# A change to a kernel

A Trainium2 kernel in Tile for eight cores. Each change is traced through the code before it is run; then its result is given, and at the end why.

## The inputs

From the reference program:

~~~python
D_MODEL = 1024
BATCH = 1
SEQ = 1024
DEPTH = 2
DEC_BATCH = 1
DEC_SEQ = 256
PAST_LEN = 128
N_MIXERS = 2
N_ATTN_LAYERS = (DEPTH + 1) // 2
N_SSM_LAYERS = DEPTH // 2
GROUP_PATTERNS = ((128, 1), (512, 4), (2048, 16))
N_ATT_GROUPS = len(GROUP_PATTERNS)
HEADS_PER_GROUP = 16
HEAD_DIM = 64
ATT_WIDTH = HEADS_PER_GROUP * HEAD_DIM
ATT_IN_COLS = N_ATT_GROUPS * 3 * ATT_WIDTH + ATT_WIDTH
ROPE_THETA = 10000.0
SSM_WIDTH = D_MODEL
SSM_GROUP = 16
SSM_GROUPS = SSM_WIDTH // SSM_GROUP
SSM_STATE = 64
SSM_CHUNK = 128
DT_MIN = 0.001
DT_MAX = 0.1
NORM_EPS = 1e-6
kernel_name = "hybrid_dilated_attn_s5_encoder"
~~~

The reference program's inputs, by name, type and shape, before any split over the cores:

~~~text
x_prompt: bfloat16 [1, 1024, 1024]
x_sample: bfloat16 [1, 256, 1024]
attn_norm: bfloat16 [1, 1024]
attn_w_in: bfloat16 [1, 1024, 10240]
attn_w_out: bfloat16 [1, 1024, 1024]
ssm_norm: bfloat16 [1, 1024]
ssm_w_in: bfloat16 [1, 1024, 2048]
ssm_a_re: bfloat16 [1, 2, 64, 64]
ssm_a_im: bfloat16 [1, 2, 64, 64]
ssm_log_step: bfloat16 [1, 2, 64]
ssm_b_re: bfloat16 [1, 2, 64, 64, 16]
ssm_b_im: bfloat16 [1, 2, 64, 64, 16]
ssm_c_re: bfloat16 [1, 2, 64, 16, 64]
ssm_c_im: bfloat16 [1, 2, 64, 16, 64]
ssm_d: bfloat16 [1, 1024]
ssm_w_glu: bfloat16 [1, 1024, 1024]
ssm_b_glu: bfloat16 [1, 1024]
ssm_w_out: bfloat16 [1, 1024, 1024]
final_norm: bfloat16 [1024]
~~~

## The kernel

This version passes the check below. Parts that the changes do not touch are left out, as marked.

~~~python
import math
import numpy as np
import concourse.bass as bass
import concourse.tile as tile
from concourse import mybir
F32 = mybir.dt.float32
BF = mybir.dt.bfloat16
H = mybir.dt.float16
AF = mybir.ActivationFunctionType
ALU = mybir.AluOpType
X = mybir.AxisListType.X
D = 1024
KC = 8
TP, TS = 1024, 256
T = TP + TS
NEG = -1.0e30
ALL8 = ("core_a", "core_b", "hbm")
GROUPS = [list(range(8))]
ET = mybir.EngineType
EPS = 1e-6
def input_shard_spec():
    g = (None, None, ALL8)
    return {
        "x_prompt": (None, ALL8, None),
        "x_sample": (None, ALL8, None),
        "ssm_a_re": g + (None,),
        "ssm_a_im": g + (None,),
        "ssm_log_step": g,
        "ssm_b_re": g + (None, None),
        "ssm_b_im": g + (None, None),
        "ssm_c_re": g + (None, None),
        "ssm_c_im": g + (None, None),
        "ssm_d": (None, ALL8),
    }
class Seg:
    def __init__(self, seq, g):
        self.seq, self.g = seq, g
        self.off = 0 if seq == 0 else TP
        self.S = TP if seq == 0 else TS
        self.dil = (1, 4, 16)[g]
        self.L = self.S // self.dil
        self.banded = self.L >= 128
        if self.banded:
            self.nt = self.L // 128
            self.cols = [(c, t) for c in range(self.dil) for t in range(self.nt)]
            self.vt = []
            for c in range(self.dil):
                b = [0] + list(range(64, self.L, 128)) + [self.L]
                self.vt += [(c, b[i], b[i + 1]) for i in range(len(b) - 1)]
            self.w = min(256, self.L)
            if self.nt == 2:
                self.w = 192
        else:
            self.cols = list(range(self.S // 128))
            self.vt = [(j, 0, 128) for j in self.cols]
            self.w = 128
        self.ncol = len(self.cols)
    def toks(self, ap, c, lo, hi):
        if self.banded:
            return ap[:, self.dil * lo + c:self.dil * (hi - 1) + c + 1:self.dil]
        st = self.ncol
        return ap[:, st * lo + c:st * (hi - 1) + c + 1:st]
    def q(self, ap, col):
        if self.banded:
            c, t = self.cols[col]
            return self.toks(ap, c, 128 * t, 128 * t + 128)
        return self.toks(ap, col, 0, 128)
    def win(self, col):
        if self.banded:
            c, t = self.cols[col]
            lo, hi = max(0, 128 * t - 64), min(self.L, 128 * t + 192)
            return lo, hi, lo - (128 * t - 64)
        return 0, 128, 256 if self.L == 64 else 384
    def k(self, ap, col):
        lo, hi, _ = self.win(col)
        return self.toks(ap, self.cols[col][0] if self.banded else col, lo, hi)
    def blocks(self, col):
        if not self.banded:
            return [(0, 128, col)]
        c, t = self.cols[col]
        lo, hi, _ = self.win(col)
        mid = 128 * t + 64
        base = c * (self.nt + 1)
        return [(0, mid - lo, base + t), (mid - lo, hi - mid, base + t + 1)]
SEGS = {(s, g): Seg(s, g) for s in range(2) for g in range(3)}
def consts():
    c = {}
    inv = 10000.0 ** (-np.arange(0, 64, 2, dtype=np.float64) / 64)
    inv = inv.astype(np.float32)
    ang = np.arange(TP, dtype=np.float32)[:, None] * inv[None, :]
    cs = np.tile(np.concatenate([np.cos(ang).T[:, :512], np.sin(ang).T[:, :512], np.cos(ang).T[:, 512:], np.sin(ang).T[:, 512:]], 1), (4, 1))
    c["cs"] = cs
    p = np.arange(128)[:, None]
    k = np.arange(256)[None, :] - p
    band = np.where((k >= 0) & (k <= 128), 0.0, NEG)
    q = np.arange(128)
    b64 = np.where(q[:, None] % 2 == q[None] % 2, 0.0, NEG)
    b16 = np.where(q[:, None] % 8 == q[None] % 8, 0.0, NEG)
    c["mask"] = np.concatenate([band, b64, b16], 1)
    gf = [np.arange(n)[None, :] // d == p for n, d in ((512, 4), (1024, 8), (256, 2))]
    c["gf"] = np.concatenate(gf, 1)
    ms = [p % d == np.arange(d)[None] for d in (4, 8, 2)]
    c["ms"] = np.concatenate(ms, 1)
    E = np.zeros((128, 8, 240))
    for g in range(8):
        for cc in range(16):
            E[16 * g + cc, g, 112 + cc] = 1
    c["E"] = E.reshape(128, -1)
    nv = np.zeros((2, 17))
    nv[0, :8] = np.arange(7, -1, -1)
    nv[1, :8] = np.arange(8)
    nv[0, 8:] = np.arange(9)
    nv[1, 8:] = np.arange(8, -1, -1)
    kv = np.concatenate([np.arange(128), np.arange(32)])
    sg = np.ones((128, 1))
    sg[:64, 0] = -1
    c["f32s"] = np.concatenate([np.tile(nv.reshape(1, -1), (128, 1)), np.tile(kv[None], (128, 1)), sg,
                                np.full((128, 1), np.pi / 2), np.full((128, 1), EPS)], 1)
    c["bo"] = p % 32 == q[None] % 32
    c["id"] = np.eye(128)
    c["d16"] = np.arange(16)[:, None] == np.arange(128)[None] % 16
    return c
DBG = None
def kernel(tc, ins, outs):
    import ml_dtypes
    nc = tc.nc
    V, A, G, PE, SP = nc.vector, nc.scalar, nc.gpsimd, nc.tensor, nc.sync
    C = consts()
    I32 = mybir.dt.int32
    def dbg(name, t, shape, dt):
        if DBG is not None:
            d = nc.dram_tensor("dbg_" + name, list(shape), dt)
            SP.dma_start(out=d[:], in_=t)
    def load_const(pool, name, dt, q=SP):
        a = C[name].astype({BF: ml_dtypes.bfloat16, H: np.float16, F32: np.float32}[dt])
        t = pool.tile(list(a.shape), dt, name="k_" + name)
        q.dma_start(out=t[:], in_=nc.inline_tensor(a, name="c_" + name)[:, :])
        return t
    def rsqrt(pool, y, x, shape, nm):
        t = pool.tile(shape, F32, name="rt" + nm)[:]
        A.activation(out=y, in_=x, func=AF.Abs_reciprocal_sqrt, scale=1.0 / D, bias=epst)
        V.tensor_scalar(out=x, in0=x, scalar1=1.0 / D, scalar2=EPS, op0=ALU.mult, op1=ALU.add)
        V.tensor_tensor(out=t, in0=y, in1=y, op=ALU.mult)
        V.scalar_tensor_tensor(out=t, in0=t, scalar=-0.5, in1=x, op0=ALU.mult, op1=ALU.mult)
        V.scalar_tensor_tensor(out=y, in0=t, scalar=1.5, in1=y, op0=ALU.add, op1=ALU.mult)
    def tt(e, out, in0, in1, op=ALU.mult):
        e.tensor_tensor(out=out, in0=in0, in1=in1, op=op)
    MAGIC = 12582912.0
    DG = 16
    pid = SP.partition_id()
    from contextlib import ExitStack
    with ExitStack() as es:
        K = es.enter_context(tc.sbuf_pool(name="keep", bufs=1))
        B = es.enter_context(tc.sbuf_pool(name="big", bufs=1))
        xo = K.tile([128, D], BF, name="xo")
        xos = K.tile([32, D], BF, name="xos")
        idb = K.tile([128, 128], BF, name="idb")
        idh = K.tile([128, 128], H, name="idh")
        gTb = K.tile([128, 3, KC], BF, name="gTb")
        gT = K.tile([128, 3, KC], F32, name="gT")
        g1, g2 = gT[:, 0], gT[:, 1]
        fs = K.tile([128, 197], F32, name="fs")
        nvv = fs[:, 0:34].rearrange("p (d n) -> p d n", d=2)
        kv, sgn, hpi, epst = fs[:, 34:194], fs[:, 194:195], fs[:, 195:196], fs[:, 196:197]
        yT = K.tile([128, 8, 160], BF, name="yT")
        yAll = K.tile([128, 8, 160], BF, name="yAll")
        bg = K.tile([128, KC], F32, name="bg")
        zer = K.tile([128, 512], H, name="zer")
        ones = K.tile([128, 128], BF, name="ones")
        def load_vec(i, nm):
            with nc.allow_non_contiguous_dma(reason="small"):
                SP.dma_start(out=gTb[:, i], in_=ins[nm][0, :].rearrange("(k p) -> p k", p=128))
        def cdram(name, dt):
            a = C[name].astype({BF: ml_dtypes.bfloat16, H: np.float16, F32: np.float32}[dt])
            return nc.inline_tensor(a, name="c_" + name)[:, :]
        Wb = K.tile([128, DG, 128], BF, name="Wb")
        Wb2 = K.tile([128, DG, 128], BF, name="Wb2")
        Wc = K.tile([128, DG, 9, 16], BF, name="Wc")
        Wc2 = K.tile([128, DG, 9, 16], BF, name="Wc2")
        M0 = K.tile([128, 8, 128], BF, name="M0")
        ck = K.tile([128, DG, 160], BF, name="ck")
        sk = K.tile([128, DG, 160], BF, name="sk")
        rho = K.tile([128, DG], F32, name="rho")
        xTp = B.tile([128, KC, TP], H, name="xTp", tag="a")
        xTs = B.tile([128, KC, TS], H, name="xTs", tag="a2")
        QK = B.tile([128, 8, T], H, name="QK", tag="b")
        Wall = B.tile([128, KC, 10, 128], BF, name="Wall", tag="c")
        PO = {}
        off = 0
        for key, S_ in SEGS.items():
            PO[key] = (off, S_.ncol, S_.w)
            off += 2 * S_.ncol * S_.w
        Pall = B.tile([128, off], H, name="Pall", tag="p")
        R = B.tile([128, 8192], H, name="R", tag="r")
        def P(s, g):
            o, n, w = PO[s, g]
            return Pall[:, o:o + 2 * n * w].rearrange("p (h n w) -> p h n w", h=2, n=n)
        wsrc = ins["attn_w_in"][0].rearrange("(k p) n -> p k n", p=128)
        QG = {("q", 0): 0, ("q", 1): 1, ("k", 0): 2, ("k", 1): 3, ("q", 2): 4, ("k", 2): 5,
              ("v", 0): 6, ("v", 1): 7, ("v", 2): 8, "z": 9}
        def load_slots(lo, hi):
            for key, i in QG.items():
                if lo <= i < hi:
                    base = 9 * D if key == "z" else (3 * key[1] + "qkv".index(key[0])) * D
                    SP.dma_start(out=Wall[:, :, i, :], in_=wsrc[:, :, bass.ds(pid * 128 + base, 128)])
        def a2a(dst, src):
            with tc.collective(replica_groups=GROUPS, shared_outs=[dst[:]], sems=1) as cc:
                inc = cc.remote_dma_broadcast_einops(dst[:], src[:], remote_sem=cc.sems[0], rearrange="R p S c -> S p R c")
                cc.wait_inc(cc.sems[0], inc, acquire=[dst[:]])
        def load_wt(name, lo, hi, tag):
            t = B.tile([128, KC, hi - lo], BF, name=f"w_{name}{lo}", tag=tag)
            SP.dma_start(out=t[:], in_=ins[name][0].rearrange("(k p) n -> p k n", p=128)[:, :, lo:hi])
            return t
        LW = {}
        def tail_loads():
            LW["wz"] = load_wt("ssm_w_in", D, 2 * D, "b")
            LW["wo"] = load_wt("attn_w_out", 0, D, "a")
            LW["wi"] = load_wt("ssm_w_in", 0, D, "c")
            Ec = LW["Ec"] = B.tile([128, 1920], BF, name="Ec", tag="a2")
            SP.dma_start(out=Ec[:], in_=cdram("E", BF))
        def exchange_y():
            a2a(yAll, yT)
            LW["w2"] = load_wt("ssm_w_out", 0, D, "r")
            wg = LW["wg"] = B.tile([128, KC, D], BF, name="wg", tag="p")
            G.tensor_copy(out=wg[:, 0, 0:1], in_=yAll[:, 0, 0:1])
            SP.dma_start(out=wg[:], in_=ins["ssm_w_glu"][0].rearrange("(k p) n -> p k n", p=128))
        PS = es.enter_context(tc.psum_pool(name="ps1", bufs=1))
        def mm_tile(nm="mm", dt=F32, n=512):
            return PS.tile([128, n], dt, name=nm, tag="mm", bufs=3)
        def st_tile(nm, shape, dt):
            return PS.tile(shape, dt, name=nm, tag="st", bufs=1)
        with tc.sbuf_pool(name="mid", bufs=1) as CT, tc.sbuf_pool(name="att", bufs=1) as AT:
            araw = CT.tile([16, 4, 64], BF, name="araw")
            lsb = CT.tile([128, DG], BF, name="lsb")
            xm = CT.tile([128, KC, 160], H, name="xm", tag="xm")
            Bs = CT.tile([128, 2, DG, 16], BF, name="Bs")
            dT16 = CT.tile([16, 8], BF, name="dT16")
            d16 = CT.tile([16, 128], F32, name="d16")
            cr = CT.tile([128, 2, 3, 64], BF, name="craw")
            mask = AT.tile([128, 512], BF, name="mask")
            gf = AT.tile([128, 1792], BF, name="gf")
            ms = AT.tile([128, 14], F32, name="ms")
            def pall(o, n, dt):
                w = n * (2 if dt in (F32, I32) else 1)
                v = Pall[:, o:o + w]
                return v if dt == H else v.bitcast(dt)
            wvs = []
            def repack(slots, act=False):
                wv = AT.tile([128, KC, 2, 128], BF, name="wv", bufs=2)
                for gg_ in range(2):
                    for hh_ in range(2):
                        c0 = 64 * gg_ + 32 * hh_
                        (A.copy if act else V.tensor_copy)(
                            out=wv[:, :, :, c0:c0 + 32],
                            in_=Wall[:, :, slots[gg_], 64 * hh_:64 * hh_ + 64].rearrange("p k (f c) -> p k f c", f=2))
                wvs.append(wv)
            man = tc.manual_schedule(engines={ET.PE, ET.DVE, ET.Activation, ET.Pool, ET.SP})
            man.__enter__()
            SP.dma_start(out=xo[:], in_=ins["x_prompt"][0])
            SP.dma_start(out=xos[:], in_=ins["x_sample"][0])
            SP.dma_start(out=fs[:], in_=cdram("f32s", F32))
            SP.dma_start(out=idb[:], in_=cdram("id", BF))
            load_vec(0, "attn_norm")
            load_slots(0, 2)
            for i, nm in ((0, "ssm_a_re"), (2, "ssm_a_im")):
                SP.dma_start(out=araw[:, i, :], in_=ins[nm][0].rearrange("d g p -> (d g) p"))
            SP.dma_start(out=lsb[:], in_=ins["ssm_log_step"][0].rearrange("d g -> (d g)").partition_broadcast(128))
            junk, xs, xss = pall(7168, D, BF), pall(5120, D, H), pall(6144, D, H)[0:32]
            ss = CT.tile([128, 2], F32, name="ss")
            rr = CT.tile([128, 2], F32, name="rr")
# ... lines 271 to 286 left out
            for kk in range(2):
# ... lines 288 to 292 left out
                for i in range(4):
# ... lines 294 to 296 left out
                    else:
                        V.tensor_scalar(out=xm[:, k, :], in0=ps[:, 160 * i:160 * i + 160], scalar1=g1[:, k:k + 1], scalar2=None, op0=ALU.mult)
            with tc.collective(replica_groups=GROUPS, shared_outs=[xTp[:], xTs[:]], sems=3) as cc:
                xp4 = xTp[:].rearrange("p k (r t) -> p k r t", t=128)
                xs4 = xTs[:].rearrange("p k (r t) -> p k r t", t=32)
                incs = []
                for i, (dst, src) in enumerate(((xp4[:, 0:4], xm[:, 0:4, 0:128]), (xp4[:, 4:8], xm[:, 4:8, 0:128]), (xs4, xm[:, :, 128:160]))):
                    incs.append(cc.remote_dma_broadcast_einops(dst, src, remote_sem=cc.sems[i], repeat="R p k t -> S p k R t"))
                for i, dst in enumerate((xp4[:, 0:4], xp4[:, 4:8], xs4)):
                    cc.wait_inc(cc.sems[i], incs[i], acquire=[dst])
            G.memset(R[:, 0:1], 0.0)
            G.memset(mask[:, 0:1], 0.0)
            G.memset(Wall[:, 0, 2:10, 0], 0.0)
            G.memset(gf[:, 0:1], 0.0)
            SP.dma_start(out=R[:, 0:2048], in_=cdram("cs", H))
            load_slots(2, 4)
            load_slots(4, 6)
            SP.dma_start(out=mask[:], in_=cdram("mask", BF))
            load_slots(6, 8)
            with nc.allow_non_contiguous_dma(reason="small"):
                for i, (a_, b_) in enumerate((("ssm_b_re", "ssm_b_im"), ("ssm_b_im", "ssm_b_re"))):
                    for hh, nm in enumerate((a_, b_)):
                        SP.dma_start(out=Bs[64 * hh:64 * hh + 64, i], in_=ins[nm][0].rearrange("d g p c -> p (d g) c"))
                SP.dma_start(out=dT16[:], in_=ins["ssm_d"][0].rearrange("(g c) -> c g", c=16))
            for d in range(2):
                for i, nm in enumerate(("ssm_c_re", "ssm_c_im", "ssm_c_re")):
                    SP.dma_start(out=cr[:, d, i, :], in_=ins[nm][0, d].rearrange("g c p -> (g c) p"))
            SP.dma_start(out=d16[:], in_=cdram("d16", F32))
            load_slots(8, 10)
            load_vec(1, "ssm_norm")
            load_vec(2, "ssm_b_glu")
            SP.dma_start(out=gf[:], in_=cdram("gf", BF))
            SP.dma_start(out=ms[:], in_=cdram("ms", F32))
            repack((0, 1))
            for i in (0, 2):
                V.tensor_copy(out=araw[:, i + 1, :], in_=araw[:, i, :])
            are = CT.tile([128, DG], F32, name="are")
            aim = CT.tile([128, DG], F32, name="aim")
            for i, t in enumerate((are, aim)):
                ps = st_tile("pa", [128, 16], BF)
                PE.transpose(ps[:], araw[:, 2 * i:2 * i + 2, :].rearrange("p a b -> p (a b)"), idb[0:16, 0:16])
                V.tensor_copy(out=t[:], in_=ps[:])
            dt_ = CT.tile([128, DG], F32, name="dt")
            A.activation(out=dt_[:], in_=lsb[:], func=AF.Exp)
            ldr = CT.tile([128, DG], F32, name="ldr")
            tt(V, ldr[:], are[:], dt_[:])
            ldi = CT.tile([128, DG], F32, name="ldi")
            tt(V, ldi[:], aim[:], dt_[:])
            def frac(dst, src, shape, nm, t=None, e=V):
                if t is None:
                    t = CT.tile(shape, F32, name="fr" + nm)[:]
                e.tensor_scalar(out=t, in0=src, scalar1=MAGIC, scalar2=-MAGIC, op0=ALU.add, op1=ALU.add)
                tt(e, dst, src, t, ALU.subtract)
            turns = CT.tile([128, DG], F32, name="turns")
            V.tensor_scalar(out=turns[:], in0=ldi[:], scalar1=1.0 / (2 * math.pi), scalar2=None, op0=ALU.mult)
            frac(turns[:], turns[:], [128, DG], "a")
            turn8 = CT.tile([128, DG], F32, name="turn8")
            V.tensor_scalar(out=turn8[:], in0=turns[:], scalar1=8.0, scalar2=None, op0=ALU.mult)
            frac(turn8[:], turn8[:], [128, DG], "b")
            TW = 6.283185
            def trig(dst_c, dst_s, arg, shape, nm, t, e=V):
                frac(arg, arg, shape, nm, t, e)
                A.activation(out=dst_s, in_=arg, func=AF.Sin, scale=TW)
                A.activation(out=arg, in_=arg, func=AF.Abs)
                A.activation(out=dst_c, in_=arg, func=AF.Sin, scale=-TW, bias=hpi)
            pw_m = CT.tile([128, DG, 17], F32, name="pw_m", tag="u2")
            pw_a = CT.tile([128, DG, 17], F32, name="pw_a", tag="u1")
# ... lines 364 to 369 left out
            pr = CT.tile([128, DG, 17], F32, name="pr")
            pi = CT.tile([128, DG, 17], F32, name="pi")
            trig(pr[:], pi[:], pw_a[:], [128, DG, 17], "p", pall(0, 272, F32).rearrange("p (g k) -> p g k", k=17))
            t1 = CT.tile([128, DG], F32, name="t1")
            t2 = CT.tile([128, DG], F32, name="t2")
            den = CT.tile([128, DG], F32, name="den")
# ... lines 376 to 385 left out
            def chirp(d):
                karg, t, d8 = kargs[d]
                V.tensor_scalar(out=t, in0=karg, scalar1=MAGIC, scalar2=-MAGIC, op0=ALU.add, op1=ALU.add)
                tt(G, karg, karg, t, ALU.subtract)
                A.activation(out=sk[:, d8], in_=karg, func=AF.Sin, scale=TW)
                A.activation(out=karg, in_=karg, func=AF.Abs)
                A.activation(out=ck[:, d8], in_=karg, func=AF.Sin, scale=-TW, bias=hpi)
            chirp(0)
            repack((2, 3), True)
            BLK = ((0, 512), (512, 512), (1024, 256))
            last = {"n": 0}
            def xk(k, o, n):
                return xTp[:, k, o:o + n] if o < TP else xTs[:, k, o - TP:o - TP + n]
# ... lines 399 to 414 left out
            def proj(pt, wv, f, o, n, ks):
                for k in ks:
                    PE.matmul(pt[:, 0:n], wv[:, k, f, :], xk(k, o, n), start=(k == 0), stop=(k == KC - 1))
            def proj_rope(wv, outs_):
                for o, n in BLK:
                    for f in range(2):
                        pt = mm_tile()
                        for k in range(KC):
                            PE.matmul(pt[:, 0:n], wv[:, k, f, :], xk(k, o, n), start=(k == 0), stop=(k == KC - 1))
                            if k < KC - 1:
                                yield n
                        rope(f, pt, o, n, outs_)
                        yield n
            nat = AT.tile([128, 3, 10, 2, 2], F32, name="nat")
            stA = AT.tile([128, 80], F32, name="stA")
            stB = AT.tile([128, 3, 80], BF, name="stB")
            stD = AT.tile([128, 2, 80], F32, name="stD")
            SO = {(0, 1): (0, 32, 8), (0, 2): (32, 64, 8), (1, 1): (64, 72, 2), (1, 2): (72, 80, 2)}
            def stv(t, s, g):
                a, b, n = SO[s, g]
                return t[..., a:b].rearrange("p (q h c) -> p q h c", h=2, c=n)
            def stat(s, g, col, q, h):
                if g == 0:
                    return nat[:, 0, 8 * s + col, q, h:h + 1]
                return stv(stA[:], s, g)[:, q, h, col:col + 1]
            scb = [PS.tile([128, 2, 256], F32, name="sc", tag="sc", bufs=4) for _ in range(4)]
            def quad(tiles):
                todo = []
                last["q"] = last.get("q", 1) ^ 1
                for f in range(2):
                    for i, (s, g, h, col) in enumerate(tiles):
                        S_ = SEGS[s, g]
# ... lines 447 to 462 left out
            VT = {}
            def values(g):
                for s in range(2):
                    S_ = SEGS[s, g]
                    nv = len(S_.vt)
                    vt = AT.tile([128, nv, 128], H, name=f"V{s}{g}")
# ... lines 469 to 472 left out
                    for lst, m in ((full, 128), (half, 64)):
                        for b0 in range(0, len(lst), 4):
                            part = lst[b0:b0 + 4]
                            ps = mm_tile()
                            for jj, i in enumerate(part):
                                for k in range(KC):
                                    PE.matmul(ps[0:m, jj * 128:(jj + 1) * 128], S_.toks(x_[:, k, :], *S_.vt[i]),
# ... lines 480 to 489 left out
            sz = AT.tile([128, T], H, name="sz")
            def gate():
                for o, n in BLK:
                    ps = mm_tile()
                    for k in range(KC):
                        PE.matmul(ps[:, 0:n], Wall[:, k, 9, :], xk(k, o, n), start=(k == 0), stop=(k == KC - 1))
                        yield n
                    A.activation(out=sz[:, o:o + n], in_=ps[:, 0:n], func=AF.Tanh, scale=0.5)
                    V.scalar_tensor_tensor(out=sz[:, o:o + n], in0=sz[:, o:o + n], scalar=1.0, in1=ps[:, 0:n], op0=ALU.add, op1=ALU.mult)
            def advance(gen, cols):
                n = 0
                while n < cols:
                    c = next(gen, None)
                    if c is None:
                        return
                    n += c
            ALL = 10 ** 9
            qa = [(0, 0, 128)]
            p3 = [mm_tile() for _ in range(3)]
            for ks in (range(4), range(4, 8)):
                for pt, f, o in zip(p3, (0, 1, 0), (0, 0, 512)):
                    proj(pt, wvs[0], f, o, 512, ks)
            rope(0, p3[0], 0, 512, qa)
# ... lines 513 to 524 left out
            nr = CT.tile([128, DG], F32, name="nr")
            ni = CT.tile([128, DG], F32, name="ni")
# ... lines 527 to 529 left out
            fr = CT.tile([128, DG], F32, name="fr")
            fi = CT.tile([128, DG], F32, name="fi")
# ... lines 532 to 542 left out
            repack((4, 5), True)
            from itertools import chain
            sh = [128, DG, 16]
            def bc(t):
                return t[:].unsqueeze(2).to_broadcast(sh)
            Bb1 = CT.tile(sh, F32, name="Bb1")
            Bb2 = CT.tile(sh, F32, name="Bb2")
            u1 = CT.tile(sh, F32, name="u1", tag="u1")
            u2 = CT.tile(sh, F32, name="u2", tag="u2")
# ... lines 552 to 557 left out
            Bbb = CT.tile(sh, BF, name="Bbb")
            G.tensor_copy(out=Bbb[:], in_=Bb1[:])
            Cs = CT.tile([128, 2, DG, 16], F32, name="Cs")
# ... lines 561 to 563 left out
                    def ctr(d=d, i=i):
                        ps = st_tile("pc", [128, 128], BF)
                        PE.transpose(ps[:], cr[:, d, i:i + 2, :].rearrange("p a b -> p (a b)"), idb[:])
                        A.activation(func=AF.Copy, out=Cs[:, i, 8 * d:8 * d + 8, :], in_=ps[:].rearrange("p (g c) -> p g c", c=16))
# ... lines 568 to 571 left out
            def power_tables():
                y2_ = CT.tile([128, DG, 8], F32, name="y2_")
                G.tensor_scalar(out=y2_[:], in0=pi[:, :, 0:8], scalar1=sgn, scalar2=None, op0=ALU.mult)
                x1_ = CT.tile([128, DG, 9], F32, name="x1_")
                G.tensor_scalar(out=x1_[:], in0=pr[:, :, 8:17], scalar1=sgn, scalar2=-1.0, op0=ALU.mult, op1=ALU.mult)
                s4, s5 = [128, 4, 8, 16], [128, 4, 9, 16]
                for q in range(4):
                    d4 = slice(4 * q, 4 * q + 4)
                    wt = CT.tile(s5, F32, name="wt", tag="wt")[:, :, 0:8]
                    wu = CT.tile(s5, F32, name="wu", tag="wu")[:, :, 0:8]
                    wtb = CT.tile([128, 4, 128], BF, name=f"wtb{q}")
# ... lines 583 to 585 left out
                    def tr(d4=d4, wtb=wtb):
                        ps = st_tile("pw", [128, 512], BF)
                        for i in range(4):
                            PE.transpose(ps[:, 128 * i:128 * i + 128], wtb[:, i, :], idb[:])
                        pv4 = ps[:].rearrange("p (g x) -> p g x", x=128)
                        A.activation(func=AF.Copy, out=Wb[:, d4, :], in_=pv4)
                        G.tensor_copy(out=Wb2[:, d4, 0:64], in_=Wb[:, d4, 64:128])
                        G.tensor_scalar(out=Wb2[:, d4, 64:128], in0=Wb[:, d4, 0:64], scalar1=-1.0, scalar2=None, op0=ALU.mult)
                    midt.append(tr)
                    vt_ = CT.tile(s5, F32, name="vt_", tag="wt")
                    vu = CT.tile(s5, F32, name="vu", tag="wu")
# ... lines 597 to 610 left out
            dTf = CT.tile([16, 8], F32, name="dTf")
            V.tensor_copy(out=dTf[:], in_=dT16[:])
            Kc = CT.tile([16, 8, 240], BF, name="Kc", tag="xm")
            k0 = CT.tile([16, 8, 16], F32, name="k0")
# ... lines 615 to 643 left out
            GF = {(0, 1): (0, 4, 0), (0, 2): (512, 8, 4), (1, 1): (1536, 2, 12), (1, 2): (1536, 2, 12)}
            F = R[:, 0:3840].rearrange("p (g t) -> p g t", g=3)
            def weights():
# ... lines 647 to 651 left out
                for s in range(2):
                    nT = 8 if s == 0 else 2
                    for g in (1, 2):
# ... lines 655 to 664 left out
                        tmp = AT.tile([128, 32, 8], F32, name="fwt", bufs=2)[:, 0:4 * nT, 0:nd]
# ... lines 666 to 668 left out
                bmin = AT.tile([128, 10, 2], F32, name="bmin")
                tt(V, bmin[:], nat[:, 0, :, 0, :], nat[:, 1, :, 0, :], ALU.min)
                tt(V, bmin[:], bmin[:], nat[:, 2, :, 0, :], ALU.min)
                ef = AT.tile([128, 3, 10, 2], F32, name="ef")
# ... lines 673 to 676 left out
                dd = AT.tile([128, 3, 10, 2], F32, name="dd")
                tt(V, dd[:], ef[:], nat[:, :, :, 1, :])
                den = AT.tile([128, 10, 2], F32, name="den_")
# ... lines 680 to 682 left out
                fh = AT.tile([128, 3, 10, 2], H, name="fh")
# ... lines 684 to 687 left out
                fl += [[(g, t) for g in range(3)] for t in (8, 9)]
                for k, lst in enumerate(fl):
                    ps = OB["F"][:] if k % 2 else st_tile("F", [128, 512], F32)[:]
                    for n, (g, t) in enumerate(lst):
                        for h in range(2):
                            PE.matmul(ps[64 * h:64 * h + 64, 128 * n:128 * n + 128], fh[:, g, t, h:h + 1].to_broadcast([128, 64]), idh[:],
# ... lines 694 to 725 left out
            def zero_bank(b_):
                PE.matmul(b_, zer[:, 0:128], zer[:], start=True, stop=False, skip_group_check=True)
            OB = {}
# ... lines 729 to 745 left out
            for s, g in ((0, 0), (0, 1), (1, 0), (1, 1), (1, 2), (0, 2)):
                    S_ = SEGS[s, g]
# ... lines 748 to 751 left out
            def flip(i):
                s, g, m, part = batches[i]
                ps = scb[i % 2][:].rearrange("p a b -> p (a b)").bitcast(H).rearrange("p (a h q) -> p a h q", a=4, h=2)
                for jj, (col, co, w, vi) in enumerate(part):
                    for h in range(2):
                        PE.transpose(ps[0:m, jj, h, :], P(s, g)[:, h, col, co:co + w], idh[:])
                PT = AT.tile([128, 4, 2, 128], H, name="PT", bufs=3)
# ... lines 759 to 764 left out
            def attend(i, PT, only=None):
                s, g, m, part = batches[i]
                S_ = SEGS[s, g]
                for jj, (col, co, w, vi) in enumerate(part):
                    if s == 1:
                        pieces = [(ob[0], lambda a: S_.q(a, col), 0, 128)]
# ... lines 771 to 782 left out
                if only is None and (i + 1 == len(batches) or batches[i + 1][0:2] != (s, g)):
                    for b_, o_ in enumerate(ob):
                        todo.append((g, 2 if s else b_, o_, 256 if s else 512))
            wgen = weights()
# ... lines 787 to 792 left out
            for i in range(len(batches)):
                PT = flip(i)
# ... lines 795 to 819 left out
            for j in range(8):
                SP.dma_start(out=M0[16 * j:16 * j + 16, :, :], in_=Kc[:, :, (7 - j) * 16:(7 - j) * 16 + 128])
            exchange_y()
            dbg("M0", M0[:], [128, 8, 128], BF)
# ... lines 824 to 826 left out
        with tc.sbuf_pool(name="ph2", bufs=1) as P2, \
# ... lines 828 to 833 left out
            def pt():
                last["b"] += 1
                return ring[(last["b"] - 1) % len(ring)]
            def v3(ps, n):
                return ps[:, 0:160 * n].rearrange("p (a t) -> p a t", t=160)
            def clear(ps, n=512):
                PE.matmul(ps[:, 0:n], zer[:, 0:128], zer[:, 0:n], start=True, stop=False, skip_group_check=True)
            def hold(ps, n):
                for _ in range(n):
                    PE.matmul(ps[:], zer[:, 0:128], zer[:], start=True, stop=True, skip_group_check=True)
            warm = P2.tile([128, 2], F32, name="warm")
            A.activation(out=warm[:, 0:1], in_=ones[:, 0:1], func=AF.Abs_reciprocal_sqrt)
            x1h = P2.tile([128, 8, 128], BF, name="x1h")
            x1l = P2.tile([128, 8, 128], BF, name="x1l")
            x1s = P2.tile([128, 8, 32], F32, name="x1s")
            xg = P2.tile([128, 8, 160], BF, name="xg")
            sq = P2.tile([128, 8, 160], BF, name="sq")
            xb = [pt() for _ in range(3)]
            for ps, (a, b) in zip(xb, N3):
                clear(ps)
                for n in range(a, b):
# ... lines 855 to 858 left out
            hold(pss, 4)
            for ps, (a, b) in zip(xb, N3):
                for n in range(a, b):
                    c0 = 160 * (n - a)
# ... lines 863 to 867 left out
            uS = P2.tile([128, 8, 160], BF, name="uS")
            uA = P2.tile([128, 8, 160], BF, name="uA")
            sz2 = P2.tile([128, 8, 160], BF, name="sz2")
            rB = P2.tile([128, 160], F32, name="rB")
            sB = P2.tile([128, 160], F32, name="sB")
            rb_t = P2.tile([128, 160], F32, name="rb_t")
            def project(w_, a, b):
                ps = pt()
                for n in range(a, b):
                    c0 = 160 * (n - a)
                    for k in range(KC):
                        PE.matmul(ps[:, c0:c0 + 160], w_[:, k, 128 * n:128 * n + 128], xg[:, k, :], start=(k == 0), stop=(k == KC - 1))
                return ps
            def rb3(a, b):
                return rB[:].unsqueeze(1).to_broadcast([128, b - a, 160])
            ub = [pt() for _ in N3]
            for p_, (a, b) in zip(ub, N3):
                clear(p_, 160 * (b - a))
            for ka, kb in N3:
                for p_, (a, b) in zip(ub, N3):
                    for n in range(a, b):
                        c0 = 160 * (n - a)
# ... lines 890 to 899 left out
            A.activation(out=warm[:, 1:2], in_=rB[:, 0:1], func=AF.Gelu_apprx_tanh)
            for ps, (a, b) in zip(ub, N3):
                tt(V, uS[:, a:b], v3(ps, b - a), rb3(a, b))
            a2a(uA, uS)
            for ps, (a, b) in zip(xb, N3):
                A.activation(out=x1h[:, a:b], in_=v3(ps, b - a)[:, :, 0:128], func=AF.Copy)
                A.activation(out=x1s[:, a:b], in_=v3(ps, b - a)[:, :, 128:160], func=AF.Copy)
                tt(V, x1l[:, a:b], v3(ps, b - a)[:, :, 0:128], x1h[:, a:b], ALU.subtract)
            def gate2(ps, a, b):
                zf = R2.tile([128, 480], F32, name="zf", bufs=1)
                zv = zf[:, 0:160 * (b - a)]
                tt(V, v3(zf, b - a), v3(ps, b - a), rb3(a, b))
                th = R2.tile([128, 480], F32, name="th", bufs=1)
                A.activation(out=th[:, 0:160 * (b - a)], in_=zv, func=AF.Tanh, scale=0.5)
                V.scalar_tensor_tensor(out=sz2[:, a:b].rearrange("p a b -> p (a b)"), in0=th[:, 0:160 * (b - a)], scalar=1.0, in1=zv, op0=ALU.add, op1=ALU.mult)
# ... lines 915 to 918 left out
            rt = P2.tile([128, DG, 160], F32, name="rt")
            G.tensor_copy(out=rt[:], in_=rho[:].unsqueeze(2).to_broadcast([128, DG, 160]))
            h1 = P2.tile([128, DG, 160], BF, name="h1")
            h2 = P2.tile([128, DG, 160], BF, name="h2")
# ... lines 923 to 927 left out
            U = P2.tile([128, 8, 160], BF, name="U")
# ... lines 929 to 933 left out
                        rs = slice(32 * rt_, 32 * rt_ + 32)
                        PE.matmul(tl[rt_][:, 0:160], E3[rs, g, 112 - 16 * j:240 - 16 * j], uflat[rs, j, :], start=(j == 0), stop=(j == 7), tile_position=(32 * rt_, 0))
                for rt_ in range(4):
                    g = 2 * rt_ + half
                    pv_ = tl[rt_][:, 0:160].rearrange("p (r k) -> p r k", k=20)
                    for o_, i_ in ((U[:, g, 0:128].rearrange("p (r k) -> p r k", k=16), pv_[:, :, 0:16]),
                                   (U[:, g, 128:160].rearrange("p (r k) -> p r k", k=4), pv_[:, :, 16:20])):
                        if rt_ % 2:
                            A.activation(out=o_, in_=i_, func=AF.Copy)
                        else:
                            V.tensor_copy(out=o_, in_=i_)
            Y = P2.tile([128, 8, 160], BF, name="Y")
            order = [0, 2, 4, 6, 1, 3, 5, 7]
            stg = {}
            def drive(g):
                dgs = slice(g, g + 9, 8)
                pp = [pt(), pt()]
                for i, w in ((1, Wb2), (0, Wb)):
                    PE.matmul(pp[i][:, 0:160], w[:, g, :], U[:, g, :], start=True, stop=True, skip_group_check=True)
                    PE.matmul(pp[i][:, 160:288], w[:, 8 + g, :], U[:, g, 0:128][:, ::-1], start=True, stop=True, skip_group_check=True)
                    PE.matmul(pp[i][:, 288:320], w[:, 8 + g, :], U[:, g, 128:160][:, ::-1], start=True, stop=True, skip_group_check=True)
                s2 = R2.tile([128, 2, 160], BF, name="s2", bufs=3)
                A.activation(out=s2[:], in_=v3(pp[1], 2), func=AF.Copy)
                s1 = R2.tile([128, 2, 160], BF, name="s1", bufs=3)
                A.activation(out=s1[:], in_=v3(pp[0], 2), func=AF.Copy)
                m2 = R2.tile([128, 2, 160], BF, name="m2", bufs=3)
                tt(G if g % 4 in (2, 3) else V, m2[:], s2[:], sk[:, dgs, :])
                m1 = R2.tile([128, 2, 160], BF, name="m1", bufs=3)
                tt(V, m1[:], s1[:], ck[:, dgs, :])
                stg[g] = (m1, m2)
            def combine2(g):
                m1, m2 = stg[g]
                pa = pt()
                for i, m in enumerate((m1, m2)):
                    PE.matmul(pa[:, 0:320], idb[:], m[:].rearrange("p a b -> p (a b)"), start=(i == 0), stop=(i == 1))
                stg[g] = pa
            def scan(g):
                dgs = slice(g, g + 9, 8)
                pa = stg[g]
                gg = R2.tile([128, 2, 160], BF, name="gg", bufs=3)
                for d in range(2):
                    V.tensor_tensor_scan(out=gg[:, d, :], data0=rt[:, 8 * d + g, :], data1=pa[:, 160 * d:160 * d + 160], initial=0.0, op0=ALU.mult, op1=ALU.add)
                tt(V, h1[:, dgs, 1:160], gg[:, :, 0:159], ck[:, dgs, 0:159])
                tt(G, h2[:, dgs, 1:160], gg[:, :, 0:159], sk[:, dgs, 0:159])
                for t in (h1, h2):
                    G.memset(t[:, dgs, 128:129], 0.0)
            def emit(g):
                ps = pt()
                PE.matmul(ps[:, 0:160], M0[:, g, :], U[:, g, :], start=True, stop=False, skip_group_check=True)
                for hh, wc in ((h1, Wc), (h2, Wc2)):
                    PE.matmul(ps[:, 0:160], wc[:, g, 1:9, :].rearrange("p a b -> p (a b)"), hh[:, g, :], start=False, stop=False, skip_group_check=True)
                    wb_ = wc[:, 8 + g, 0:8, :].rearrange("p a b -> p (a b)")
                    PE.matmul(ps[:, 0:128], wb_, hh[:, 8 + g, 0:128][:, ::-1], start=False, stop=False, skip_group_check=True)
                    PE.matmul(ps[:, 128:160], wb_, hh[:, 8 + g, 128:160][:, ::-1], start=False, stop=(hh is h2), skip_group_check=True)
                A.activation(out=Y[:, g, :], in_=ps[:, 0:160], func=AF.Gelu_apprx_tanh)
            glS = P2.tile([128, 8, 160], BF, name="glS")
            glA = P2.tile([128, 8, 160], BF, name="glA")
            gj = glS[:].rearrange("p r (k j) -> p j r k", j=8)
            def gather_y(g):
                for i2 in range(2):
                    for rt_ in range(4):
                        i = 2 * rt_ + i2
                        rs = slice(32 * rt_, 32 * rt_ + 32)
                        PE.matmul(tl[rt_][:, 160 * i2:160 * i2 + 160], E3[rs, i, 112 - 16 * g:240 - 16 * g], Y[rs, g, :], start=False, stop=False,
                                  skip_group_check=True, tile_position=(32 * rt_, 0))
            held = []
            def keep(i):
                zb[i] = project(wz, *N3[i])
                hold_bank()
            def hold_bank():
                k_ = (last["b"] - 1) % len(ring)
                held.append(ring.pop(k_))
                last["b"] = k_
            def free_banks():
                last["b"] %= len(ring)
                ring[last["b"]:last["b"]] = held
                last["b"] += len(held)
                del held[:]
            for i in range(11):
                if i < 8:
                    drive(order[i])
                if i == 2:
                    keep(1)
                if i == 4:
                    keep(2)
                if 1 <= i < 9:
                    combine2(order[i - 1])
                    scan(order[i - 1])
                if i == 8:
                    tl = []
                    for _ in range(4):
                        tl.append(pt())
                        hold_bank()
                    for t in tl:
                        clear(t, 320)
                if i >= 3:
                    emit(order[i - 3])
                    if i >= 9:
                        for q in range(5) if i == 9 else (i - 5,):
                            gather_y(order[q])
            gather_y(order[6])
            gather_y(order[7])
            for rt_ in range(4):
                pv = v3(tl[rt_], 2)
                for o_, i_ in ((gj[:, 2 * rt_:2 * rt_ + 2, :, 0:16], pv[:, :, 0:128].rearrange("p a (r k) -> p a r k", k=16)),
                               (gj[:, 2 * rt_:2 * rt_ + 2, :, 16:20], pv[:, :, 128:160].rearrange("p a (r k) -> p a r k", k=4))):
                    if rt_ % 2:
                        A.activation(out=o_, in_=i_, func=AF.Copy)
                    else:
                        V.tensor_copy(out=o_, in_=i_)
            a2a(glA, glS)
            for i in (1, 2):
                gate2(zb[i], *N3[i])
            free_banks()
            px2 = [pt(), pt()]
            for p_ in px2:
                clear(p_)
            for i, xx in enumerate((x1h, x1l)):
                for n in range(8):
                    PE.matmul(px2[n // 4][:, 128 * (n % 4):128 * (n % 4) + 128], xx[:, n, 0:128], idb[:], start=False, stop=False, skip_group_check=True)
            FP = B.tile([128, 8192], BF, name="FP", tag="c")
            fnb, fin, fins, junk2 = FP[:, 0:1024], FP[:, 1280:2304], FP[:, 2304:2560], FP[:, 2560:3584]
            finsA = FP[:, 4096:6144].rearrange("p (r f) -> p r f", r=8)
            SP.dma_start(out=fnb, in_=ins["final_norm"][:].partition_broadcast(128))
            fnT = P2.tile([128, KC], BF, name="fnT")
            with nc.allow_non_contiguous_dma(reason="small"):
                SP.dma_start(out=fnT[:], in_=ins["final_norm"][:].rearrange("(k p) -> p k", p=128))
            vv = sq
            for a, b in N3:
                V.scalar_tensor_tensor(out=sz2[:, a:b].rearrange("p a b -> p (a b)"), in0=sz2[:, a:b].rearrange("p a b -> p (a b)"), scalar=0.25,
                                       in1=glA[:, a:b].rearrange("p a b -> p (a b)"), op0=ALU.mult, op1=ALU.mult)
            for a, b in N3:
                ps = pt()
                for n in range(a, b):
                    c0 = 160 * (n - a)
                    for k in range(KC):
                        PE.matmul(ps[:, c0:c0 + 160], wg[:, k, 128 * n:128 * n + 128], glA[:, k, :], start=(k == 0), stop=(k == KC - 1))
                for n in range(a, b):
                    c0 = 160 * (n - a)
                    th = R2.tile([128, 160], F32, name="th2")
                    A.activation(out=th[:], in_=ps[:, c0:c0 + 160], func=AF.Tanh, scale=0.5, bias=bg[:, n:n + 1])
                    V.scalar_tensor_tensor(out=vv[:, n, :], in0=th[:], scalar=1.0, in1=sz2[:, n, :], op0=ALU.add, op1=ALU.mult)
            A.activation(out=warm[:, 1:2], in_=vv[:, 7, 0:1], func=AF.Abs_reciprocal_sqrt, scale=0.0, bias=ones[:, 0:1])
            def out_k(k, hf):
                PE.matmul(px2[hf][:], vv[:, k, 0:128], w2[:, k, 512 * hf:512 * hf + 512], start=False, stop=(k == 7), skip_group_check=True)
            for k in range(5):
                for hf in range(2):
                    out_k(k, hf)
            for hf in (1, 0):
                for k in range(5, 8):
                    out_k(k, hf)
            pxs = pt()
            for n in range(8):
                for k in range(KC):
                    PE.matmul(pxs[:, 32 * n:32 * n + 32], w2[:, k, 128 * n:128 * n + 128], vv[:, k, 128:160], start=(k == 0), stop=(k == 7))
            ss2 = P2.tile([128, 4], F32, name="ss2")
            nt = P2.tile([128, 4], F32, name="nt")
            A.activation(out=junk2[:, 0:512], in_=px2[1][:], func=AF.Square, accum_out=ss2[:, 1:2])
            A.activation(out=junk2[:, 512:1024], in_=px2[0][:], func=AF.Square, accum_out=ss2[:, 0:1])
            V.tensor_scalar(out=ss2[:, 1:2], in0=ss2[:, 1:2], scalar1=1.0 / D, scalar2=EPS, op0=ALU.mult, op1=ALU.add)
            A.activation(out=nt[:, 0:1], in_=ss2[:, 0:1], func=AF.Abs_reciprocal_sqrt, scale=1.0 / D, bias=ss2[:, 1:2])
            V.scalar_tensor_tensor(out=ss2[:, 0:1], in0=ss2[:, 0:1], scalar=1.0 / D, in1=ss2[:, 1:2], op0=ALU.mult, op1=ALU.add)
            def newton(y, x, t):
                tt(V, t, y, y)
                V.scalar_tensor_tensor(out=t, in0=t, scalar=-0.5, in1=x, op0=ALU.mult, op1=ALU.mult)
                V.scalar_tensor_tensor(out=y, in0=t, scalar=1.5, in1=y, op0=ALU.add, op1=ALU.mult)
            newton(nt[:, 0:1], ss2[:, 0:1], nt[:, 1:2])
            finA = B.tile([128, 8, D], BF, name="finA", tag="b")
            for hf in range(2):
                V.scalar_tensor_tensor(out=fin[:, 512 * hf:512 * hf + 512], in0=px2[hf][:], scalar=nt[:, 0:1], in1=fnb[:, 512 * hf:512 * hf + 512], op0=ALU.mult, op1=ALU.mult)
            x2s = P2.tile([128, 8, 32], F32, name="x2s")
            sqs = P2.tile([128, 8, 32], BF, name="sqs")
            fT = P2.tile([128, 8, 32], BF, name="fT")
            rs = P2.tile([128, 3, 32], F32, name="rs")
            tt(V, x2s[:], pxs[:, 0:256].rearrange("p (n t) -> p n t", t=32), x1s[:], ALU.add)
            A.activation(out=sqs[:], in_=x2s[:], func=AF.Square)
            tt(V, x2s[:], x2s[:], fnT[:].unsqueeze(2).to_broadcast([128, 8, 32]))
            psb = pt()
            for n in range(8):
                PE.matmul(psb[:, 0:32], ones[:], sqs[:, n, :], start=(n == 0), stop=(n == 7))
            A.activation(out=rs[:, 0], in_=psb[:, 0:32], func=AF.Abs_reciprocal_sqrt, scale=1.0 / D, bias=epst)
            V.tensor_scalar(out=rs[:, 1], in0=psb[:, 0:32], scalar1=1.0 / D, scalar2=EPS, op0=ALU.mult, op1=ALU.add)
            newton(rs[:, 0], rs[:, 1], rs[:, 2])
            tt(V, fT[:], x2s[:], rs[:, 0].unsqueeze(1).to_broadcast([128, 8, 32]))
            psc = pt()
            for n in range(8):
                c = n // 2
                PE.matmul(psc[32 * c:32 * c + 32, 128 * (n % 2):128 * (n % 2) + 128], fT[:, n, :], idb[:], start=True, stop=True,
                          skip_group_check=True, tile_position=(0, 32 * c))
            V.tensor_copy(out=fins, in_=psc[:, 0:256])
            with tc.collective(replica_groups=GROUPS, shared_outs=[finA[:], finsA], sems=3) as cc:
                dsts = (finA[:, :, 0:512], finA[:, :, 512:1024], finsA)
                srcs = (fin[:, 0:512], fin[:, 512:1024], fins)
                incs = [cc.remote_dma_broadcast_einops(d_, s_, remote_sem=cc.sems[i], repeat="R p f -> S p R f") for i, (d_, s_) in enumerate(zip(dsts, srcs))]
                for i, d_ in enumerate(dsts):
                    cc.wait_inc(cc.sems[i], incs[i], acquire=[d_])
            o0 = outs[0][0].rearrange("(r p) d -> p r d", p=128)
            for hf in range(2):
                SP.dma_start(out=o0[:, :, 512 * hf:512 * hf + 512], in_=finA[:, :, 512 * hf:512 * hf + 512])
            for c in range(4):
                A.dma_start(out=outs[1][0].rearrange("(r p) d -> p r d", p=32)[:, :, 256 * c:256 * c + 256], in_=finsA[32 * c:32 * c + 32])
        man.__exit__(None, None, None)
~~~

## The check

Each version is built for the chip and then run in the instruction-level simulator with its race detector on. The run must end, and the outputs must be finite and agree with the reference within bounds. A version can fail by a data race, a semaphore race, a deadlock, NaN or inf, wrong values, a read of memory that it has not written, or a refusal by the build. The simulator fills memory that was never written with NaN and refuses most reads of bytes that still belong to an earlier tile. Tile gives a tile its slot at its first write; tiles of one tag take their slots in the order in which the code first writes them, while other ready work may be reordered; a deadlock over slots is found when the kernel is built.

## Change 1, to the kernel above

~~~diff
--- before.py
+++ after.py
@@ -2,6 +2,8 @@
 import numpy as np
 import concourse.bass as bass
 import concourse.tile as tile
+from concourse.libnrt import PhysicalAddress, get_dma_mask_from_physical
+from concourse.replica_groups import logical_to_physical_core_id
 from concourse import mybir
 F32 = mybir.dt.float32
 BF = mybir.dt.bfloat16
@@ -1121,15 +1123,22 @@
                 PE.matmul(psc[32 * c:32 * c + 32, 128 * (n % 2):128 * (n % 2) + 128], fT[:, n, :], idb[:], start=True, stop=True,
                           skip_group_check=True, tile_position=(0, 32 * c))
             V.tensor_copy(out=fins, in_=psc[:, 0:256])
+            man.__exit__(None, None, None)
             with tc.collective(replica_groups=GROUPS, shared_outs=[finA[:], finsA], sems=3) as cc:
                 dsts = (finA[:, :, 0:512], finA[:, :, 512:1024], finsA)
                 srcs = (fin[:, 0:512], fin[:, 512:1024], fins)
-                incs = [cc.remote_dma_broadcast_einops(d_, s_, remote_sem=cc.sems[i], repeat="R p f -> S p R f") for i, (d_, s_) in enumerate(zip(dsts, srcs))]
-                for i, d_ in enumerate(dsts):
-                    cc.wait_inc(cc.sems[i], incs[i], acquire=[d_])
+                for arm in tc.SwitchCoreId([ET.Pool]):
+                    rank, first = arm.logical % 8, arm.logical - arm.logical % 8
+                    here = PhysicalAddress.from_phys(logical_to_physical_core_id(arm.logical, arm.node_id_4))
+                    to = PhysicalAddress.from_phys(logical_to_physical_core_id(first, arm.node_id_4))
+                    for i, (d_, s_) in enumerate(zip(dsts, srcs)):
+                        cc.remote_dma(d_[:, rank], s_, remote_sem=cc.sems[i], pid=to.pnc, routing_id=to.rid,
+                                      dma_engine_mask=get_dma_mask_from_physical(here.phys, to.phys))
+                    if rank == 0:
+                        for i, d_ in enumerate(dsts):
+                            cc.wait_inc(cc.sems[i], 4 * 16 + 4 * 8, acquire=[d_])
             o0 = outs[0][0].rearrange("(r p) d -> p r d", p=128)
             for hf in range(2):
                 SP.dma_start(out=o0[:, :, 512 * hf:512 * hf + 512], in_=finA[:, :, 512 * hf:512 * hf + 512])
             for c in range(4):
                 A.dma_start(out=outs[1][0].rearrange("(r p) d -> p r d", p=32)[:, :, 256 * c:256 * c + 256], in_=finsA[32 * c:32 * c + 32])
-        man.__exit__(None, None, None)
~~~

### Trace

1. The hunks in order.
   - Two imports are added: `PhysicalAddress`, `get_dma_mask_from_physical`, `logical_to_physical_core_id`. They touch no buffer.
   - `man.__exit__(None, None, None)` moves from the end to just after `V.tensor_copy(out=fins, in_=psc[:, 0:256])`. The collective and the output DMAs now lie outside the manual schedule.
   - The three `remote_dma_broadcast_einops` calls and three waits become a `tc.SwitchCoreId([ET.Pool])` with one arm per core. Each arm issues three `cc.remote_dma` to core `first`. Only the arm with `rank == 0` waits, for `4 * 16 + 4 * 8` on each of three semaphores.
   - The final `man.__exit__` is removed. `finA` (tag "b") and `finsA` (inside `FP`, tag "c") are touched; the output DMAs are unchanged.

2. Manual schedule. Is the context closed exactly once? There is one `man.__enter__()` and one remaining `__exit__`, so the pair balances. The collective after it still depends on `fin` and `fins` through tile accesses: `fin` is written by the two `V.scalar_tensor_tensor` calls and `fins` by the `V.tensor_copy`. These are tracked dependencies, so leaving the manual order does not remove them.

3. Shapes. `finA` is `[128, 8, D]`, so `d_[:, rank]` for `finA[:, :, 0:512]` is [128, 512], equal to `fin[:, 0:512]`. The second is [128, 512] against `fin[:, 512:1024]`. `finsA` is `FP[:, 4096:6144]` viewed as r=8, f=256, so `finsA[:, rank]` is [128, 256], equal to `fins = FP[:, 2304:2560]`. Rank 0 writes elements 4096 to 4352 of `FP`, rank 3 writes 4864 to 5120, rank 7 writes 5888 to 6144. These are disjoint, and also disjoint from `fin` (1280 to 2304), `fins` and `junk2` (2560 to 3584). The layouts are sound.

4. Where the data goes. `first = arm.logical - arm.logical % 8`. For logical 0, first is 0; for logical 3, first is 0; for logical 7, first is 0. Every sender addresses core 0. On core 0 slots 0 to 7 of all three destinations are filled. On cores 1 to 7 nothing is delivered. Previously `repeat="R p f -> S p R f"` delivered each core's block to every core.

5. The count on core 0. Is 96 the total? Each semaphore receives from eight senders. The constant implies four senders contribute 16 and four contribute 8, one split by the engine mask. The Trainium skill says a DMA counts the engines it runs on, up to 16, and that only the full completion count shows that all data landed. What `get_dma_mask_from_physical` returns per route is not printed, so whether the sum is 96 is neither confirmed nor refuted. Each of the three destinations has its own `cc.sems[i]`, so increments of different pieces are not mixed. This point stays open as a risk of a hang or an early wait, not as a finding.

6. Engine legality. The arms run on Pool only, and the sources and destinations are SBUF, not PSUM. `fins` was copied out of PSUM by the vector engine first. No operand breaks the rule that DMA and GpSimd cannot reach PSUM.

7. Does anything else fill `finA` on core 1? The tile is created by `finA = B.tile([128, 8, D], BF, name="finA", tag="b")`. The code shows no local write to it: no memset, copy or load names `finA`. Its only writers are the remote transfers of the final collective, and by step 4 none targets core 1. The same search for `finsA`: `FP` is written locally only in `fnb`, `fin`, `fins` and `junk2`, elements 0 to 1024 and 1280 to 3584. Elements 4096 to 6144 get no local write.

8. Are the readers limited to core 0? The output DMAs stand after the collective and outside the `for arm` loop:
   `SP.dma_start(out=o0[:, :, 512 * hf:512 * hf + 512], in_=finA[:, :, 512 * hf:512 * hf + 512])` for hf 0 and 1, and `A.dma_start(... in_=finsA[32 * c:32 * c + 32])` for c 0 to 3. No `if` and no core id guards them. Cores 1 to 7 therefore execute all six.

9. What core 1 would read. Tag "b" was held by `QK` (8 x 1280 x 2 = 20480 bytes per partition), then by `wz` (8 x 1024 x 2 = 16384 bytes). `finA` is 16384 bytes, so its bytes there are the former `wz` bytes. Tag "c" held `Wall` and then `wi`; `finsA` occupies bytes 8192 to 12288 of the slot, inside the 16384 bytes of `wi`. On core 1 neither range has been written under its new name when read.

10. Could the `acquire=[d_]` count as the write everywhere? The wait with `acquire` is inside `if rank == 0`, so only that arm's instruction stream contains it. `shared_outs=[finA[:], finsA]` declares the ranges to the collective, which may satisfy the build's tracking of a tile without a local writer. A declaration moves no bytes on core 1. The simulator refuses a read of bytes that still belong to an earlier tile, which is the state step 9 describes.

11. Could it instead be a race? On cores 1 to 7 no write to `finA` exists to race with the read. On core 0, each of the three ranges has its wait with `acquire` before the DMAs, so the reads there are ordered if 96 is right. The sources `fin` and `fins` are not rewritten after the sends.

12. Would the values matter if the read were allowed? Cores 1 to 7 would store weight bytes into their `outs`, which is wrong if those outputs are compared. If only core 0's output is compared and stale bytes go unnoticed, the gather alone would suffice; that is the main way to a pass.

13. Weighing. The fault met first is the unguarded read of `finA` and `finsA` on seven cores that received nothing, and it occurs on every schedule. Wrong values on those cores come after it. The open count of 96 could give a hang on core 0, but no printed line shows it wrong. The forecast is a refused read of unwritten, earlier-owned SBUF bytes, with the treatment of `shared_outs` as the chief uncertainty.

Verdict before the run: it reads memory that it has not written, or goes out of bounds (chance of passing: 24 in 100).

### Result

The version read memory that it had not written, or went out of bounds.

~~~text
concourse.bass_interp.WorkerFailure: Worker process crashed during simulation: 2 (exit code 1), 6 (exit code 1)
Worker 2 raised RuntimeError: Attempt to read data for sbuf tensor FP_2531 (id: 205) accessed memory that's potentially conflicting with
- w_ssm_w_in0_1325 (line 213, id: 112)
(The other workers' errors are in this exception's `raised`, and on stderr.)
~~~

## Trying a fix

Steps 8 and 9 found this. `FP_2531` holds `finsA`; `w_ssm_w_in0_1325` is `wi`, the earlier tile of tag "c". Worker 2 received nothing, yet ran the unguarded `A.dma_start`. The `finA` stores have the same slip, so all six need a branch for the core gathered to.

~~~diff
--- before.py
+++ after.py
@@ -1139,6 +1139,8 @@
                             cc.wait_inc(cc.sems[i], 4 * 16 + 4 * 8, acquire=[d_])
             o0 = outs[0][0].rearrange("(r p) d -> p r d", p=128)
-            for hf in range(2):
-                SP.dma_start(out=o0[:, :, 512 * hf:512 * hf + 512], in_=finA[:, :, 512 * hf:512 * hf + 512])
-            for c in range(4):
-                A.dma_start(out=outs[1][0].rearrange("(r p) d -> p r d", p=32)[:, :, 256 * c:256 * c + 256], in_=finsA[32 * c:32 * c + 32])
+            for arm in tc.SwitchCoreId([ET.SP, ET.Activation]):
+                if arm.logical % 8 == 0:
+                    for hf in range(2):
+                        SP.dma_start(out=o0[:, :, 512 * hf:512 * hf + 512], in_=finA[:, :, 512 * hf:512 * hf + 512])
+                    for c in range(4):
+                        A.dma_start(out=outs[1][0].rearrange("(r p) d -> p r d", p=32)[:, :, 256 * c:256 * c + 256], in_=finsA[32 * c:32 * c + 32])
~~~

Only the core that receives all eight blocks now reads `finA` and `finsA`, and its stores still wait for the announced counts. The other cores skip both queues' stores. The new risks are a comparison that wants outputs from every core, and a total other than 96, which the refused read could have hidden as a hang or a race. A branch on SP and Activation may also meet a build rule. A pass is more likely than not. Chance of passing: 68 in 100.

The patched version passed the check.

The run confirms that guarding the stores clears the refusal, and in the simulator (not run on a chip) the build accepts the second `tc.SwitchCoreId` and the total of 96 holds. The patch cures the fault. Given up are the stores of cores 1 to 7, which the check does not need. The `finA` guard was not tested apart from the `finsA` guard, so its need rests on the code.

## Why change 1 failed

The deciding rule, refusal of a read of bytes that still belong to an earlier tile, comes from the check. The count does not help: `cc.wait_inc` only announces it, and padding at the join makes the other cores' totals match without moving data. In the kernel before the change, `repeat="R p f -> S p R f"` pushed each block to all cores.

On a chip (not run) the old bytes would be stored without an error. Whether that spoils the result depends on whose `outs` is used, which is not printed.

The trace in hindsight. Steps 4, 8 and 9 decided it.

Step 10 is false in "so only that arm's instruction stream contains it": `cc.wait_inc` puts no instruction in any arm, and readers after the join wait on every core for the largest announced count, padded there. Step 1's "Only the arm with `rank == 0` waits" has the same error. Neither alters the finding, since a count moves no bytes.

The doubt in step 5 is settled for the simulator: the patched version keeps `4 * 16 + 4 * 8`, 96. Step 10's doubt about `shared_outs` is settled too: declaring the range did not prevent the refusal.

To carry over. When a broadcast to all cores becomes a gather to one, check that every later read of the destination is limited to the receiving core, or that something else has written the bytes under the destination's own name on each other core that reads them. A count announced or padded at the join of the arms does not put data on the others.
